# A change to a kernel

A Trainium2 kernel in raw Bass. Each change is traced through the code before it is run; then its result is given, and at the end why.

## The inputs

From the reference program:

~~~python
D_MODEL = 1024
BATCH = 1
SEQ = 512
DEPTH = 1
HEAD_DIM = 64
A_HEADS = 8
A_WIDTH = A_HEADS * HEAD_DIM
DECAY_LORA = 64
ICLR_LORA = 64
GATE_LORA = 160
GN_EPS = 64e-5
B_HEADS = 8
B_WIDTH = B_HEADS * HEAD_DIM
MOBA_BLOCK = 256
MOBA_TOP_K = 3
MOBA_Q_CHUNK = 16
FFN_HIDDEN = ((8 * D_MODEL // 3 + 255) // 256) * 256
RMS_EPS = 1e-6
SHIFT_WIDTH = 3 * A_WIDTH + DECAY_LORA + ICLR_LORA + GATE_LORA
PROJ_WIDTH = SHIFT_WIDTH + 3 * B_WIDTH + 2 * D_MODEL
kernel_name = "hybrid_rwkv7_moba_gated_block"
_drawn_inputs = setup_inputs
def setup_inputs(seed: int = 0) -> dict:
    key = jax.random.key(seed)
    ks = jax.random.split(key, 22)
    L = DEPTH
    f32 = jnp.float32
    def nrm(k, shape, scale):
        return jax.random.normal(k, shape, f32) * scale
    return {
        "x": nrm(ks[0], (BATCH, SEQ, D_MODEL), 1.0),
        "norm_mix_g": 1.0 + nrm(ks[1], (L, D_MODEL), 0.02),
        "w_in": nrm(ks[2], (L, D_MODEL, PROJ_WIDTH), D_MODEL ** -0.5),
        "mu_shift": jax.random.uniform(ks[3], (L, SHIFT_WIDTH), f32),
        "w0": jax.random.uniform(ks[4], (L, A_WIDTH), f32, -6.0, 0.0),
        "w_decay_up": nrm(ks[5], (L, DECAY_LORA, A_WIDTH), 0.5 * DECAY_LORA ** -0.5),
        "a0": nrm(ks[6], (L, A_WIDTH), 0.5),
        "w_iclr_up": nrm(ks[7], (L, ICLR_LORA, A_WIDTH), ICLR_LORA ** -0.5),
        "w_gate_up": nrm(ks[8], (L, GATE_LORA, A_WIDTH), GATE_LORA ** -0.5),
        "k_k": 0.85 + nrm(ks[9], (L, A_WIDTH), 0.05),
        "k_a": 1.0 + nrm(ks[10], (L, A_WIDTH), 0.05),
        "r_k": nrm(ks[11], (L, A_HEADS, HEAD_DIM), 0.1),
        "ln_x_w": 1.0 + nrm(ks[12], (L, A_WIDTH), 0.02),
        "ln_x_b": nrm(ks[13], (L, A_WIDTH), 0.02),
        "w_up_a": nrm(ks[14], (L, A_WIDTH, D_MODEL), A_WIDTH ** -0.5),
        "w_up_b": nrm(ks[15], (L, B_WIDTH, D_MODEL), B_WIDTH ** -0.5),
        "w_o": nrm(ks[16], (L, D_MODEL, D_MODEL), D_MODEL ** -0.5),
        "norm_ffn_g": 1.0 + nrm(ks[17], (L, D_MODEL), 0.02),
        "w_ffn_in": nrm(ks[18], (L, D_MODEL, 2 * FFN_HIDDEN), D_MODEL ** -0.5),
        "w_ffn_out": nrm(ks[19], (L, FFN_HIDDEN, D_MODEL), FFN_HIDDEN ** -0.5),
        "norm_final_g": 1.0 + nrm(ks[20], (D_MODEL,), 0.02),
    }
def setup_inputs(seed=0):
    import zlib
    import numpy as np
    out = dict(_drawn_inputs(seed))
    spreads = {}
    factors = {'norm_mix_g': 3.801,
     'w_decay_up': 7.212,
     'k_k': 27.079,
     'k_a': 3.041,
     'ln_x_w': 61.998,
     'ln_x_b': 59.278,
     'norm_ffn_g': 11.659,
     'norm_final_g': 8.763}
    for name, (base, spread) in spreads.items():
        noise = np.random.default_rng([zlib.crc32(name.encode()), seed]).standard_normal(out[name].shape)
        drawn = base * np.exp(spread * noise) if base else spread * noise
        out[name] = __import__('jax').numpy.asarray(drawn.astype(out[name].dtype))
    for name, factor in factors.items():
        out[name] = (out[name] * factor).astype(out[name].dtype)
    return out
~~~

## The kernel

This version passes the check below. Parts that the changes do not touch are left out, as marked.

~~~python
from contextlib import ExitStack
import concourse.bass as bass
from concourse import mybir
F32 = mybir.dt.float32
F32R = mybir.dt.float32r
U32 = mybir.dt.uint32
ALU = mybir.AluOpType
ACT = mybir.ActivationFunctionType
AX = mybir.AxisListType
P = 128
D = 1024
T = 512
KD = D // P
TT = T // P
HD = 64
# ... lines 16 to 18 left out
GL = 160
GH = GL // 2
F = 2816
FT = F // P
# ... lines 23 to 28 left out
C_WD, C_GD = 1536, 1664
C_Q = 1824
C_KB, C_VB = C_Q + 512, C_Q + 1024
C_GA = C_Q + 1536
C_GB = C_GA + D
U_LORA = 0
U_RKV = 3
U_QK = 15
U_VB = 23
U_GATE = 27
U_UP = 43
U_WO = 51
U_FI = 59
# ... lines 42 to 47 stand in the diff
NSPL = 2
PC = {}
_at = 0
for _n, _k in (("mu", 12), ("mu_wa", 1), ("mu_g", 2), ("w0", 4), ("a0", 4), ("k_k", 4), ("k_a", 4),
               ("r_k", 4), ("ln_w", 4), ("ln_b", 4), ("g_mix", 8), ("g_ffn", 8)):
    PC[_n] = (_at, _k)
    _at += _k
NPAR = _at
def build(nc, x, norm_mix_g, w_in, mu_shift, w0, w_decay_up, a0, w_iclr_up, w_gate_up, k_k, k_a, r_k,
          ln_x_w, ln_x_b, w_up_a, w_up_b, w_o, norm_ffn_g, w_ffn_in, w_ffn_out, norm_final_g, out):
    xd = x[0].rearrange("(t p) d -> p t d", p=P)
    outd = out[0].rearrange("(t p) d -> p t d", p=P)
    w_in, w_up_a, w_up_b, w_o = w_in[0], w_up_a[0], w_up_b[0], w_o[0]
    w_ffn_in, w_ffn_out = w_ffn_in[0], w_ffn_out[0]
    with ExitStack() as ctx:
        at = [(nc.sbuf_base + 31) // 32 * 32]
        top = [0]
        def sb(name, shape, dt=F32):
            t = nc.alloc_sbuf_tensor_at(name, shape, dt, offset=at[0])
            n = 4
            for s in shape[1:]:
                n *= s
            at[0] += (n + 31) // 32 * 32
            top[0] = max(top[0], at[0])
            assert at[0] <= nc.sbuf_usable_end, (name, at[0])
            return t
        def sem(name):
            return ctx.enter_context(nc.semaphore(name))
        PS = ctx.enter_context(nc.psum_tensor("PS", [P, 8, 512], F32))
        ident = sb("ident", [P, P])
        blk1 = sb("blk1", [P, P])
        par = sb("par", [P, NPAR])
        qk_dram = nc.dram_tensor("qk_scratch", (2 * NP_, P, T), F32).ap()
        omka = sb("omka", [P, 4])
        hT_hi = sb("hT_hi", [P, KD, T], F32R)
        hT_lo = sb("hT_lo", [P, KD, T], F32R)
        wraw = sb("wraw", [P, NRAW, 1024])
        w_hi = sb("w_hi", [P, NSPL, 1024], F32R)
# ... lines 86 to 91 stand in the diff
        mixers = at[0]
        at[0] = base
# ... lines 94 to 98 left out
        stage = sb("stage", [P, 2, NP_, T])
        at[0] = mixers
        xt = sb("xt", [P, TT, D])
        xn = sb("xn", [P, TT, D])
        junk = sb("junk", [P, D])
        prow = sb("prow", [P, P])
# ... lines 105 to 171 left out
        mixT_hi = sb("mixT_hi", [P, KD, T], F32R)
        mixT_lo = sb("mixT_lo", [P, KD, T], F32R)
        gmul = sb("gmul", [P, 2, 2, T])
        msum = sb("msum", [P, 2, T])
        at[0] = base
        act_hi = sb("act_hi", [P, FT, T], F32R)
        act_lo = sb("act_lo", [P, FT, T], F32R)
        x2 = sb("x2", [P, TT, D])
        at_gates = at[0]
        sgf = sb("sgf", [P, 2, T])
        gact = sb("gact", [P, 2, T])
# ... lines 183 to 203 stand in the diff
        par_T = sem("par_T")
        par_ready = sem("par_ready")
# ... lines 206 to 210 left out
        xn_ready = sem("xn_ready")
# ... lines 212 to 289 left out
        sgate_ready = sem("sgate_ready")
        gmul_ready = sem("gmul_ready")
# ... lines 292 to 297 stand in the diff
        gact_ready = sem("gact_ready")
        prod_ready = sem("prod_ready")
        acthi_ready = sem("acthi_ready")
        actlo_ready = sem("actlo_ready")
        zT_ready = sem("zT_ready")
        z_T = sem("z_T")
# ... lines 304 to 310 stand in the diff
        def wide(col, n=P):
            return col.unsqueeze(2).to_broadcast([P, col.shape[1], n])
# ... lines 313 to 316 left out
        def unit_width(u):
            return KD * GH if isinstance(u, int) and u in (U_LORA + 1, U_LORA + 2) else 1024
        def shift_bank(u):
# ... lines 320 to 325 stand in the diff
            def start_unit(u, fourth):
                slot = fourth % NRAW
                if not isinstance(u, int) or u >= NRAW:
                    sp.wait_ge(w_lo_ready, u - NRAW + 1)
                return slot
            def load_cols(u, fourth, w, c0, n=P, k0=0):
                slot = start_unit(u, fourth)
                dst = wraw[:, slot, 0:8 * n].rearrange("p (k c) -> p k c", k=8)
                src = w.rearrange("(k p) c -> p k c", p=P)
                for h in range(2):
                    sp.dma_start(dst[:, 4 * h:4 * h + 4, :], src[:, 4 * h:4 * h + 4, bass.ds(c0, n)])\
                      .then_inc(w_loaded[slot], 16)
            def load_rows(u, fourth, w, r0):
                slot = start_unit(u, fourth)
                for h in range(2):
                    sp.dma_start(wraw[:, slot, 512 * h:512 * h + 512],
# ... lines 342 to 347 stand in the diff
            load_cols(U_RKV, U_RKV, w_in, RKV_TILE[0] * P)
            sp.wait_ge(xT_ready, KD)
            sp.dma_start(wupda[0:HD, :], w_decay_up[0]).then_inc(lora_w_loaded, 16)
            sp.dma_start(wupda[HD:P, :], w_iclr_up[0]).then_inc(lora_w_loaded, 16)
            sp.dma_start(wupg[:], w_gate_up[0].rearrange("(h p) c -> p h c", p=GH)).then_inc(lora_w_loaded, 16)
            for j in range(1, 12):
                load_cols(U_RKV + j, U_RKV + j, w_in, RKV_TILE[j] * P)
            def store_qk(n):
                sp.wait_ge(fill_ready, n + 1)
                sp.dma_start(qk_dram[n].rearrange("p (a b) -> p a b", a=NP_), stage[:, n % 2, :, T - P:T])\
                  .then_inc(qk_stored[n % 2], 16)
            for n in range(2 * NP_):
                u = U_QK + n
                load_cols(u, u, w_in, (C_KB if n % 2 else C_Q) + P * (n // 2))
                if n >= 4:
                    store_qk(n - 4)
            for j in range(4):
                u = U_VB + j
                slot = start_unit(u, u)
                for h in range(2):
                    sp.dma_start(wraw[:, slot, 512 * h:512 * h + 512],
# ... lines 369 to 389 stand in the diff
                    dst = wraw[:, slot, :].rearrange("p (k c) -> p k c", k=8)
                    for h, w in enumerate((w_up_a, w_up_b)):
                        sp.dma_start(dst[:, 4 * h:4 * h + 4, :],
                                     w.rearrange("(k p) c -> p k c", p=P)[:, :, bass.ds((4 * i + m) * P, P)])\
                          .then_inc(w_loaded[slot], 16)
            for k in range(KD):
                load_rows(U_WO + k, U_WO + k, w_o, P * k)
            with sp.Fori(0, FT // 2) as i:
                for j in range(2):
                    u = U_FI + 4 * i + 2 * j
                    f = U_FI + 2 * j
                    load_cols(u, f, w_ffn_in, (2 * i + j) * P)
                    load_cols(u + 1, f + 1, w_ffn_in, F + (2 * i + j) * P)
            load_rows(U_FO, U_FO, w_ffn_out, 0)
            with sp.Fori(0, (FT - 2) // 4) as i:
# ... lines 405 to 417 stand in the diff
            def link(ins):
# ... lines 419 to 434 stand in the diff
            link(pool.memset(blk1[:], 0.0))
            pool.memset(blk1[0:HD, 0:HD], 1.0)
            link(pool.memset(blk1[HD:P, HD:P], 1.0))
            pool.memset(ss[:, 2, :], 0.0).then_inc(consts, 1)
            pool.memset(raw[:, :, 0:1], 0.0).then_inc(zeros_ready, 1)
            pool.wait_ge(xT_ready, KD)
            pool.wait_ge(par_ready, 1)
# ... lines 442 to 472 left out
            def keys(c):
# ... lines 474 to 478 left out
                link(pool.tensor_tensor(kk[:], kc, wide(pc("k_k")), ALU.mult))
                pool.tensor_tensor(sq[:], kk[:], kk[:], ALU.mult).then_inc(kkf_sq, 1)
            def factors(c):
# ... lines 482 to 485 left out
                link(pool.tensor_tensor(kp[:], aT[:], wide(pc("k_a")), ALU.mult))
# ... lines 487 to 499 left out
                pool.tensor_tensor(Kt[:], kp[:], En[:], ALU.mult).then_inc(B_K_ready, 1)
# ... lines 501 to 505 left out
                pool.tensor_tensor(kkE_R[:, par_, :, 1, :], r_c, Ep[:], ALU.mult).then_inc(kkE_R_ready, 1)
# ... lines 507 to 515 left out
                pool.tensor_tensor(rk[:], rk[:], wide(pc("r_k")), ALU.mult).then_inc(rk_ready, 1)
# ... lines 517 to 523 left out
            def after_y(c):
# ... lines 525 to 527 left out
                pool.tensor_tensor(ysq, yc[:], yc[:], ALU.mult).then_inc(ysq_ready, 1)
            def after_y2(c):
                pool.wait_ge(yrstd_ready, c + 1)
                pool.tensor_tensor(yT[:].rearrange("p i (two d) -> p two i d", two=2),
                                   yc[:].rearrange("p (two i) d -> p two i d", two=2),
                                   wide(yvar[:], HD).rearrange("p (two i) d -> p two i d", two=2),
                                   ALU.mult).then_inc(yn_ready, 1)
            def after_y3(c):
# ... lines 536 to 539 left out
                pool.tensor_tensor(yT[:], yT[:], gsb[:], ALU.mult).then_inc(ya_ready, 1)
# ... lines 541 to 561 left out
            pool.tensor_scalar(alibi[:, 0, :], dist[:], 0.5, None, ALU.mult).then_inc(alibi_ready, 1)
            pool.tensor_scalar(alibi[:, 1, :], dist[:], 0.25, None, ALU.mult).then_inc(alibi_ready, 1)
# ... lines 564 to 573 left out
        def _(act):
            def split_hi(u, fourth):
                s = fourth % NRAW
                act.wait_ge(w_loaded[s], (u - fourth % NRAW) // NRAW * 32 + 32 if isinstance(u, int)
                            else (u - s) * (32 // NRAW) + 32)
                if not isinstance(u, int) or u >= NSPL:
# ... lines 580 to 599 stand in the diff
                for k in range(KD):
                    act.wait_ge(xT_ready, which * KD + k + 1)
                    if which == 0 and k == 0:
                        act.wait_ge(par_ready, 1)
                    act.activation(hT_hi[:, k, :], PS[:, k, :], ACT.Copy, scale=pc(name, k, 1))\
                       .then_inc(hhi_ready, 1)
            h_hi(0, "g_mix")
            def raw_tile(u):
                act.wait_ge(w_used, u + 1)
                if u >= 2:
                    act.wait_ge(mixed_ready, u - 1)
                act.activation(raw[:, u % 2, 1:T + 1], PS[:, shift_bank(u), :], ACT.Copy).then_inc(raw_ready, 1)
            def lora_inputs():
# ... lines 613 to 615 left out
                act.activation(gdT[:], lmix[0:GH, 1:3, :], ACT.Sigmoid).then_inc(lora_ready, 1)
# ... lines 617 to 641 left out
            def norms(c):
                act.wait_ge(nrm2_ready, c + 1)
                act.activation(rinv[:], rinv[:], ACT.Sqrt).then_inc(nrm_ready, 1)
            def tokens(c):
                for i, (dst, bank) in enumerate(((V_tok, 2), (B_tok, 3), (K_tok, 0))):
# ... lines 647 to 650 left out
                    act.activation(dst[:], PS[:, bank, :], ACT.Copy).then_inc(tok_ready, 1)
# ... lines 652 to 677 left out
            def ystd(c):
                act.wait_ge(yvar_ready, c + 1)
                act.activation(yvar[:], yvar[:], ACT.Sqrt).then_inc(ystd_ready, 1)
# ... lines 681 to 705 left out
            def fill_out(n):
                act.wait_ge(w_used, U_QK + n + 1)
                if n >= 2:
                    act.wait_ge(qk_stored[n % 2], 16 * (n // 2))
                act.activation(stage[:, n % 2, :, T - P:T], cols(1, "p (a b) -> p a b", b=P), ACT.Copy,
# ... lines 711 to 719 stand in the diff
                merge(c, 0, 0)
                merge(c, 0, 1)
                if more:
# ... lines 723 to 725 left out
                if more:
# ... lines 727 to 733 left out
                if more:
                    exps(c + 1)
                for li in range(4, 6):
# ... lines 737 to 748 stand in the diff
            split_hi(U_VB + 3, U_VB + 3)
            ya_hi(TT - 1)
            for j in range(2, 4):
                split_hi(U_VB + j + 2, U_VB + j + 2)
            act.wait_ge(yalo_ready, TT)
            act.wait_ge(w_used, U_VB + 4)
            for t in range(TT):
                act.activation(V_b[:, t, :], PS[:, VB_BANK[t], :], ACT.Copy).then_inc(vb_ready, 1)
            def probs(h, t):
# ... lines 758 to 762 left out
                act.activation(Pr[:, k % 2, 0:n], sc[:, k % 2, 0:n], ACT.Exp, bias=nmax[:, h % 2, t:t + 1],
                               scale=-1.0, accum_out=rsum[:, h % 2, t:t + 1]).then_inc(Pr_ready, 1)
# ... lines 765 to 790 left out
            for k in range(KD):
                act.activation(gates[:, k], gates[:, k], ACT.Sigmoid).then_inc(sgate_ready, 1)
                split_hi(U_UP + k + 2, U_UP + k + 2)
                if k:
                    mix_hi(k - 1)
# ... lines 796 to 804 stand in the diff
                    u = U_FI + 4 * i + 2 * j
                    f = U_FI + 2 * j
                    split_hi(u + 2, f + 2)
                    act.wait_ge(w_used, u + 1)
                    act.activation(sgf[:, j, :], PS[:, 2 * j, :], ACT.Sigmoid).then_inc(sgf_ready, 1)
                    split_hi(u + 3, f + 3)
                    act.wait_ge(prod_ready, 2 * i + j + 3)
                    act.activation(act_hi[:, bass.ds(2 * i + j, 1), :], prod[:, j:j + 1, :], ACT.Copy)\
                       .then_inc(acthi_ready, 1)
# ... lines 814 to 822 stand in the diff
        @block.vector
        def _(dve):
# ... lines 825 to 829 left out
            def split_lo(u, fourth):
                s, q = fourth % NRAW, fourth % NSPL
                dve.wait_ge(w_hi_ready, u + 1)
                n = unit_width(u)
                dve.tensor_tensor(w_lo[:, q, 0:n], wraw[:, s, 0:n], w_hi[:, q, 0:n].bitcast(F32), ALU.subtract)\
                   .then_inc(w_lo_ready, 1)
            def mean_square(which, t):
                k = which * TT + t
# ... lines 838 to 865 stand in the diff
            def shift(u):
                np_, j = P, u % 2
                if u == U_LORA:
                    dst, mu = lmix[:, 0, :], pc("mu_wa")
                elif u < U_RKV:
                    np_ = GH
                    dst, mu = lmix[0:GH, u, :], par[0:GH, PC["mu_g"][0] + u - 1:PC["mu_g"][0] + u]
                else:
                    tile = RKV_TILE[u - U_RKV]
                    dst, mu = rkvT[:, tile, :], pc("mu", tile, 1)
# ... lines 876 to 879 left out
                dve.scalar_tensor_tensor(out=dst, in0=rawd[0:np_, j, :], scalar=mu, in1=raw[0:np_, j, 1:T + 1],
                                         op0=ALU.mult, op1=ALU.add).then_inc(mixed_ready, 1)
# ... lines 882 to 897 left out
            def scores(c):
                for q in range(10):
# ... lines 900 to 903 left out
                    if q < 2:
                        dst = M_ts[:, 4 * odd:4 * odd + 4, :]
                        mask = m_st[:].unsqueeze(1).to_broadcast([P, 4, P])
                        src = cols(q % 4, "p (h t) -> p h t", h=4)
                    else:
                        h = 4 * odd + 2 * ((q - 2) % 4 // 2)
                        dst = (MT_rb if q < 6 else LK_rk)[:, h:h + 2]
                        mask = m_si[:].unsqueeze(1).to_broadcast([P, 2, 2, P])
                        src = cols(q % 4, "p (h k t) -> p h k t", h=2, k=2)
                    dve.copy_predicated(out=dst, mask=mask.bitcast(U32), data=src).then_inc(score_ready, 1)
# ... lines 914 to 924 left out
            def merge(c, li, half):
# ... lines 926 to 928 left out
                if li < 5:
                    dve.tensor_tensor(PR[:, half], w, lmask[:, li + 1, :].unsqueeze(1).to_broadcast([P, 4, P]),
                                      ALU.mult).then_inc(pr_ready, 1)
# ... lines 932 to 939 left out
            def bonus(c):
# ... lines 941 to 943 left out
                dve.tensor_tensor(bonv[:], cols(2, "p (a b) -> p a b", b=P), rkvT[:, 8:12, c * P:(c + 1) * P],
                                  ALU.mult).then_inc(bonv_ready, 1)
            def state(c):
                src = PS[:, 0, 0:256].rearrange("p (a d) -> p a d", d=HD)
                dve.wait_ge(s_mm, c + 1)
                dve.wait_ge(gg_ready, c + 1)
                if c:
                    link(dve.tensor_tensor(S_tmp[:], src, S_sb[:], ALU.add))
                    dve.wait_ge(y_mm, c + 1)
                    dve.tensor_tensor(S_sb[:], S_tmp[:], wide(gg[:], HD), ALU.mult).then_inc(S_ready, 1)
                else:
                    dve.tensor_tensor(S_sb[:], src, wide(gg[:], HD), ALU.mult).then_inc(S_ready, 1)
            def y_centre(c):
# ... lines 957 to 962 left out
                dve.scalar_tensor_tensor(out=yc[:].rearrange("p (a b) d -> p a b d", a=2),
                                         in0=wide(ysum[:], HD).rearrange("p (a b) d -> p a b d", a=2),
                                         scalar=-1.0 / HD, in1=y.rearrange("p a (b d) -> p a b d", d=HD),
                                         op0=ALU.mult, op1=ALU.add).then_inc(yc_ready, 1)
            def y_var(c):
                dve.wait_ge(ysq_ready, c + 1)
                link(dve.tensor_reduce(yvar[:], ysq, AX.X, ALU.add))
                dve.tensor_scalar(yvar[:], yvar[:], 1.0 / HD, GN_EPS, ALU.mult, ALU.add).then_inc(yvar_ready, 1)
# ... lines 971 to 979 left out
            for u in range(N_SHIFT):
                split_lo(u + 2, u + 2)
# ... lines 982 to 987 left out
                if u == 10:
# ... lines 989 to 1001 stand in the diff
                    key_norm(c + 1)
# ... lines 1003 to 1005 left out
                if more:
# ... lines 1007 to 1010 left out
                    ya_lo(c - 1)
# ... lines 1012 to 1026 stand in the diff
            ya_lo(TT - 1)
            for j in range(2, 4):
                split_lo(U_VB + j + 2, U_VB + j + 2)
            def score_bias(h, t):
# ... lines 1031 to 1036 left out
                dve.tensor_tensor_reduce(sc[:, k % 2, 0:w], PS[:, 2 + k % 2, 0:w], alibi[:, h % 2, T - w:T],
                                         1.0, 3e38, ALU.add, ALU.min, nmax[:, h % 2, t:t + 1]).then_inc(sc_ready, 1)
            def attn_out(h):
# ... lines 1040 to 1045 left out
                dve.tensor_tensor(O_sb[:, :, HD * (h % 2):HD * (h % 2) + HD],
                                  PS[:, 6, 0:256].rearrange("p (t d) -> p t d", d=HD), wide(rrec[:, h % 2, :], HD),
                                  ALU.mult).then_inc(O_ready, 1)
# ... lines 1049 to 1055 left out
            for h in range(NH):
                p = h // 2
                for t in range(TT):
# ... lines 1059 to 1061 left out
                    if t % 2:
                        gate_half = TT * h + t
                        split_lo(U_GATE + gate_half // 2 + 2, U_GATE + gate_half // 2 + 2)
                        dve.wait_ge(w_used, U_GATE + gate_half // 2 + 1)
# ... lines 1066 to 1074 left out
            dve.memset(ss[:, 0, 0:1], 0.0).then_inc(gmul_ready, 2)
# ... lines 1076 to 1079 left out
            for k in range(KD):
                split_lo(U_UP + k + 2, U_UP + k + 2)
                dve.wait_ge(sgate_ready, k + 1)
                dve.wait_ge(w_used, U_UP + k + 1)
                dve.tensor_tensor(gmul[:, k % 2], gates[:, k], PS[:, 2 * (k % 2):2 * (k % 2) + 2, :], ALU.mult)\
# ... lines 1085 to 1087 left out
            mix_lo(KD - 1)
            for k in range(KD):
# ... lines 1090 to 1103 stand in the diff
                    u = U_FI + 4 * i + 2 * j
                    f = U_FI + 2 * j
                    k = 2 * i + j
                    split_lo(u + 2, f + 2)
                    dve.wait_ge(sgf_ready, k + 1)
                    dve.tensor_tensor(gact[:, j, :], sgf[:, j, :], PS[:, 2 * j, :], ALU.mult).then_inc(gact_ready, 1)
                    split_lo(u + 3, f + 3)
                    dve.wait_ge(gact_ready, k + 1)
                    dve.wait_ge(w_used, u + 2)
                    dve.tensor_tensor(prod[:, j, :], gact[:, j, :], PS[:, 2 * j + 1, :], ALU.mult)\
                       .then_inc(prod_ready, 1)
                    dve.wait_ge(acthi_ready, k + 1)
                    dve.tensor_tensor(act_lo[:, bass.ds(k, 1), :], prod[:, j:j + 1, :],
                                      act_hi[:, bass.ds(k, 1), :].bitcast(F32), ALU.subtract)\
                       .then_inc(actlo_ready, 1)
# ... lines 1119 to 1140 stand in the diff
                pe.matmul(out_, a_hi, b_hi, start=start, stop=False)
                pe.matmul(out_, a_hi, b_lo, start=False, stop=False)
                return pe.matmul(out_, a_lo, b_hi, start=False, stop=stop)
            def project(u, fourth, bank, width=P, act_=(hT_hi, hT_lo), k0=0, nk=KD, fresh=None):
                q = fourth % NSPL
                for k in range(nk):
                    if fresh is not None:
                        pe.wait_ge(hlo_ready, fresh + k + 1)
                    w = slice((k0 + k) * width, (k0 + k + 1) * width)
                    ins = three(PS[0:width, bank, :], w_hi[:, q, w], w_lo[:, q, w], act_[0][:, k, :],
                                act_[1][:, k, :], k == 0, k == nk - 1)
# ... lines 1152 to 1169 stand in the diff
                    pe.wait_ge(tok_ready, 3 * c)
                else:
# ... lines 1172 to 1213 left out
            def tokens(c):
                cs = slice(c * P, (c + 1) * P)
                for i, (bank, sd) in enumerate(((2, 7), (3, 8), (0, 9))):
                    pe.wait_ge(score_ready, 10 * c + sd)
                    for p in range(NP_):
                        src = (rkvT[:, 8 + p, cs], Bt[:, p, :], Kt[:, p, :])[i]
# ... lines 1220 to 1258 left out
            def fill(c, i, k0, nk):
# ... lines 1260 to 1269 left out
                if k == KD - 1:
                    ins.then_inc(w_used, 1)
# ... lines 1272 to 1342 left out
            for u in range(N_SHIFT):
# ... lines 1344 to 1346 left out
                project(u, u, shift_bank(u), GH if u in (U_LORA + 1, U_LORA + 2) else P, fresh=0 if u == 0 else None)\
                    .then_inc(w_used, 1)
# ... lines 1349 to 1355 left out
            for c in range(TT):
                more = c + 1 < TT
# ... lines 1358 to 1378 left out
            for j in range(4):
# ... lines 1380 to 1391 left out
                ins.then_inc(w_used, 1)
# ... lines 1393 to 1429 left out
            def gate(k):
                n = k // 2
                u = U_GATE + n
                q = u % NSPL
                if k % 2 == 0:
                    take(u)
                    if n >= 2:
                        pe.wait_ge(gates_stored, n - 1)
                    elif n:
                        pe.wait_ge(yT_ready, TT)
                    else:
                        pe.wait_ge(vb_ready, 1)
                for kt in range(4 * (k % 2), 4 * (k % 2) + 4):
                    w = slice(kt * P, (kt + 1) * P)
                    ins = three(PS[:, n % 2, :], w_hi[:, q, w], w_lo[:, q, w], hT_hi[:, kt, :], hT_lo[:, kt, :],
                                kt == 0, kt == KD - 1)
# ... lines 1446 to 1456 stand in the diff
                if k % 8 == 2 and k > 8:
                    out_T(k // 8 - 1)
# ... lines 1459 to 1463 left out
            with pe.Fori(0, KD // 4) as i:
                for m in range(4):
# ... lines 1466 to 1470 left out
                    project(u, U_UP + m, b + 1, act_=(obT_hi, obT_lo), k0=4, nk=4).then_inc(w_used, 1)
            def by_rows(u, fourth, k, start, stop):
# ... lines 1473 to 1479 stand in the diff
                    for h in range(2):
# ... lines 1481 to 1491 stand in the diff
                    for g in range(2):
                        u = U_FI + 4 * i + 2 * j + g
# ... lines 1494 to 1496 left out
                            pe.wait_ge(prod_ready, k + 1)
                        project(u, f, 2 * j + g, fresh=KD if j == g == 0 else None).then_inc(w_used, 1)
# ... lines 1499 to 1512 stand in the diff
            with pe.Fori(0, (FT - 2) // 4) as i:
                for j in range(4):
                    down(U_FO + 1 + 4 * i + j, U_FO + 1 + j, 4 * i + 1 + j, False, False)
            down(U_FO + FT - 1, U_FO + FT - 1, FT - 1, False, True)
            pe.wait_ge(zT_ready, KD)
            for t in range(TT):
                for m in range(KD):
                    ins = pe.transpose(PS[:, 2 * t + m // 4, (m % 4) * P:(m % 4 + 1) * P],
                                       zT[:, m, t * P:(t + 1) * P], ident[:])
                ins.then_inc(z_T, 1)
_INS = ["x", "norm_mix_g", "w_in", "mu_shift", "w0", "w_decay_up", "a0", "w_iclr_up", "w_gate_up", "k_k", "k_a",
# ... lines 1524 to 1539 left out
~~~

## The check

Each version is built for the chip and then run in the instruction-level simulator with its race detector on. The run must end, and the outputs must be finite and agree with the reference within bounds. A version can fail by a data race, a semaphore race, a deadlock, NaN or inf, wrong values, a read of memory that it has not written, or a refusal by the build. The simulator fills memory that was never written with NaN and refuses most reads of bytes that still belong to an earlier tile.

## Change 1, to the kernel above

~~~diff
--- before.py
+++ after.py
@@ -42,6 +42,8 @@
 U_FO = 103
 N_UNITS = U_FO + FT
 N_SHIFT = 15
+WO_ORDER = [2, 3, 0, 1]
+Z_ORDER = [4, 5, 6, 7, 0, 1, 2, 3]
 RKV_TILE = [4, 5, 6, 7, 0, 1, 2, 3, 8, 9, 10, 11]
 VB_BANK = [0, 5, 6, 7]
 NRAW = 4
@@ -86,6 +88,7 @@
         w_lo = sb("w_lo", [P, NSPL, 1024], F32R)
         ss = sb("ss", [P, 3, TT])
         rstd = sb("rstd", [P, 3, TT])
+        warm = sb("warm", [P, 4])
         base = at[0]
         yaT_hi = sb("yaT_hi", [P, NP_, T], F32R)
         yaT_lo = sb("yaT_lo", [P, NP_, T], F32R)
@@ -183,21 +186,23 @@
         prod = sb("prod", [P, 2, T])
         at[0] = at_gates
         gates = sb("gates", [P, KD, 2, T])
+        gfin = sb("gfin", [P, D])
         at[0] = base
         xn2 = sb("xn2", [P, TT, D])
         junk2 = sb("junk2", [P, D])
         at[0] = base
         zT = sb("zT", [P, KD, T])
         x3 = sb("x3", [P, TT, D])
-        gfin = sb("gfin", [P, D])
-        fin = sb("fin", [P, 2, D])
+        fin = sb("fin", [P, TT, D])
         junk3 = sb("junk3", [P, D])
         w_loaded = [sem(f"w_loaded{i}") for i in range(NRAW)]
         w_hi_ready = sem("w_hi_ready")
         w_lo_ready = sem("w_lo_ready")
         w_used = sem("w_used")
         prow_zero = sem("prow_zero")
-        par_loaded = sem("par_loaded")
+        warm_set = sem("warm_set")
+        par_loaded_pool = sem("par_loaded_pool")
+        par_loaded_sp = sem("par_loaded_sp")
         x_loaded = [sem(f"x_loaded{i}") for i in range(TT)]
         lora_w_loaded = sem("lora_w_loaded")
         consts = sem("consts")
@@ -292,6 +297,8 @@
         msum_ready = sem("msum_ready")
         mixhi_ready = sem("mixhi_ready")
         mixlo_ready = sem("mixlo_ready")
+        wo_mm = sem("wo_mm")
+        z_mm_out = sem("z_mm_out")
         x_again = sem("x_again")
         x2_ready = sem("x2_ready")
         sgf_ready = sem("sgf_ready")
@@ -304,7 +311,7 @@
         x3_ready = sem("x3_ready")
         gfin_loaded = sem("gfin_loaded")
         fin_ready = sem("fin_ready")
-        out_done = [sem(f"out_done{i}") for i in range(2)]
+        out_done = sem("out_done")
         def pc(name, i=0, n=None):
             o, k = PC[name]
             return par[:, o + i:o + i + (k if n is None else n)]
@@ -320,6 +327,15 @@
             return 4 + u % 2 if u else 0
         def cols(bank, shape, **k):
             return PS[:, bank, :].rearrange(shape, **k)
+        param_rows = ((mu_shift[0, 0:1536], "mu", P), (mu_shift[0, C_WD:C_WD + P], "mu_wa", P),
+                      (mu_shift[0, C_GD:C_GD + GL], "mu_g", GH), (w0[0], "w0", P), (a0[0], "a0", P),
+                      (k_k[0], "k_k", P), (k_a[0], "k_a", P), (r_k[0].rearrange("h d -> (h d)"), "r_k", P),
+                      (ln_x_w[0], "ln_w", P), (ln_x_b[0], "ln_b", P), (norm_mix_g[0], "g_mix", P),
+                      (norm_ffn_g[0], "g_ffn", P))
+        def load_param(queue, row, loaded):
+            src, name, wdt = row
+            o, k = PC[name]
+            queue.dma_start(prow[o:o + k, 0:wdt], src.rearrange("(r c) -> r c", c=wdt)).then_inc(loaded, 16)
         block = ctx.enter_context(nc.Block())
         @block.sync
         def _(sp):
@@ -342,6 +358,9 @@
                                  w[bass.ds(r0, P), 512 * h:512 * h + 512]).then_inc(w_loaded[slot], 16)
             for t in range(TT):
                 sp.dma_start(xt[:, t, :], xd[:, t, :]).then_inc(x_loaded[t], 16)
+            sp.wait_ge(prow_zero, 1)
+            for r in param_rows[1::2]:
+                load_param(sp, r, par_loaded_sp)
             load_cols(U_LORA, U_LORA, w_in, C_WD)
             for h in range(2):
                 load_cols(U_LORA + 1 + h, U_LORA + 1 + h, w_in, C_GD + GH * h, n=GH)
@@ -369,21 +388,23 @@
                                  w_in[(2 * j + h) * P:(2 * j + h + 1) * P, C_VB:C_VB + AW])\
                       .then_inc(w_loaded[slot], 16)
                 store_qk(4 + j)
+            def load_gates(k, fourth):
+                load_cols(U_GATE + 2 * k, fourth, w_in, C_GA + k * P)
+                load_cols(U_GATE + 2 * k + 1, fourth + 1, w_in, C_GB + k * P)
+            load_gates(0, U_GATE)
             sp.wait_ge(y_mm, TT)
             for i in range(2):
                 sp.wait_ge(qk_stored[i], 16 * NP_)
             for p in range(NP_):
                 sp.dma_start(qkT[:, 2 * p:2 * p + 2, :], qk_dram[2 * p:2 * p + 2].rearrange("n p t -> p n t"))\
                   .then_inc(qk_loaded[p], 16)
+            load_gates(1, U_GATE + 2)
+            with sp.Fori(1, KD // 2) as i:
+                for m in range(2):
+                    load_gates(2 * i + m, U_GATE + 2 * m)
             sp.wait_ge(yalo_ready, TT)
             for t in range(TT):
                 sp.dma_start(x2[:, t, :], xd[:, t, :]).then_inc(x_again, 16)
-            with sp.Fori(0, KD // 2) as i:
-                for m in range(2):
-                    u = U_GATE + 4 * i + 2 * m
-                    f = U_GATE + 2 * m
-                    load_cols(u, f, w_in, C_GA + (2 * i + m) * P)
-                    load_cols(u + 1, f + 1, w_in, C_GB + (2 * i + m) * P)
             with sp.Fori(0, KD // 4) as i:
                 for m in range(4):
                     slot = start_unit(U_UP + 4 * i + m, U_UP + m)
@@ -405,13 +426,12 @@
                 for j in range(4):
                     load_rows(U_FO + 1 + 4 * i + j, U_FO + 1 + j, w_ffn_out, (4 * i + 1 + j) * P)
             load_rows(U_FO + FT - 1, U_FO + FT - 1, w_ffn_out, (FT - 1) * P)
-            sp.wait_ge(w_used, N_UNITS)
+            sp.wait_ge(actlo_ready, FT)
             sp.dma_start(gfin[:], norm_final_g.partition_broadcast(P)).then_inc(gfin_loaded, 16)
             for t in range(TT):
                 sp.wait_ge(fin_ready, t + 1)
-                sp.dma_start(outd[:, t, :], fin[:, t % 2, :]).then_inc(out_done[t % 2], 16)
-            for i in range(2):
-                sp.wait_ge(out_done[i], 16 * TT // 2)
+                sp.dma_start(outd[:, t, :], fin[:, t, :]).then_inc(out_done, 16)
+            sp.wait_ge(out_done, 16 * TT)
         @block.gpsimd
         def _(pool):
             n = [0]
@@ -419,16 +439,11 @@
                 n[0] += 1
                 ins.then_inc(pool_order, 1)
                 pool.wait_ge(pool_order, n[0])
+            pool.memset(warm[:], 1.0).then_inc(warm_set, 1)
             pool.memset(prow[:], 0.0).then_inc(prow_zero, 1)
             pool.wait_ge(prow_zero, 1)
-            rows = ((mu_shift[0, 0:1536], "mu", P), (mu_shift[0, C_WD:C_WD + P], "mu_wa", P),
-                    (mu_shift[0, C_GD:C_GD + GL], "mu_g", GH), (w0[0], "w0", P), (a0[0], "a0", P),
-                    (k_k[0], "k_k", P), (k_a[0], "k_a", P), (r_k[0].rearrange("h d -> (h d)"), "r_k", P),
-                    (ln_x_w[0], "ln_w", P), (ln_x_b[0], "ln_b", P), (norm_mix_g[0], "g_mix", P),
-                    (norm_ffn_g[0], "g_ffn", P))
-            for src, name, wdt in rows:
-                o, k = PC[name]
-                pool.dma_start(prow[o:o + k, 0:wdt], src.rearrange("(r c) -> r c", c=wdt)).then_inc(par_loaded, 16)
+            for r in param_rows[0::2]:
+                load_param(pool, r, par_loaded_pool)
             link(pool.memset(tmpi[:], 1.0))
             link(pool.affine_select(out=ident[:], in_=tmpi[:], compare_op=ALU.is_equal, fill=0.0, base=0,
                                     pattern=[[-1, P]], channel_multiplier=1))
@@ -580,20 +595,24 @@
                     act.wait_ge(w_used, u - NSPL + 1)
                 n = unit_width(u)
                 act.activation(w_hi[:, fourth % NSPL, 0:n], wraw[:, s, 0:n], ACT.Copy).then_inc(w_hi_ready, 1)
-            def squares(src, junk_, which, t, ready):
+            def squares(src, junk_, which, t, ready, tile=None):
+                tile = t if tile is None else tile
                 act.wait_ge(*ready)
                 if which or t:
                     act.wait_ge(ss_ready, which * TT + t)
-                act.activation(junk_[:], src[:, t, :], ACT.Square, accum_out=ss[:, which, t:t + 1])\
+                act.activation(junk_[:], src[:, tile, :], ACT.Square, accum_out=ss[:, which, t:t + 1])\
                    .then_inc(ss_ready, 1)
             def std(k):
                 act.wait_ge(ms_ready, k + 1)
                 act.activation(rstd[:, k // TT, k % TT:k % TT + 1], ss[:, k // TT, k % TT:k % TT + 1], ACT.Sqrt)\
                    .then_inc(std_ready, 1)
+            act.wait_ge(warm_set, 1)
+            act.activation(warm[:, 1:2], warm[:, 0:1], ACT.Sqrt)
             for t in range(TT):
                 squares(xt, junk, 0, t, (x_loaded[t], 16))
-            for t in range(TT):
-                std(t)
+                if t:
+                    std(t - 1)
+            std(TT - 1)
             split_hi(0, 0)
             split_hi(1, 1)
             def h_hi(which, name):
@@ -711,9 +730,6 @@
                                scale=1.0 if n % 2 else -HD ** -0.5).then_inc(fill_ready, 1)
             for c in range(TT):
                 more = c + 1 < TT
-                if c:
-                    split_hi(U_QK + 2 * c, U_QK + 2 * c)
-                    split_hi(U_QK + 2 * c + 1, U_QK + 2 * c + 1)
                 tokens(c)
                 if c:
                     y_affine(c - 1)
@@ -737,12 +753,11 @@
                     merge(c, li, 0)
                     merge(c, li, 1)
                 fill_out(2 * c)
+                split_hi(U_QK + 2 * c + 2, U_QK + 2 * c + 2)
                 gate_out(c)
                 minus_u(c)
                 fill_out(2 * c + 1)
-                if not more:
-                    split_hi(U_VB, U_VB)
-                    split_hi(U_VB + 1, U_VB + 1)
+                split_hi(U_QK + 2 * c + 3, U_QK + 2 * c + 3)
                 ystd(c)
             split_hi(U_VB + 2, U_VB + 2)
             y_affine(TT - 1)
@@ -796,9 +811,10 @@
             mix_hi(KD - 1)
             for k in range(KD):
                 split_hi(U_WO + k + 2, U_WO + k + 2)
-            for t in range(TT):
-                squares(x2, junk2, 1, t, (x2_ready, t + 1))
-                std(TT + t)
+            act.activation(warm[:, 2:3], warm[:, 0:1], ACT.Sqrt)
+            for n, t in enumerate(WO_ORDER):
+                squares(x2, junk2, 1, n, (x2_ready, n + 1), t)
+                std(TT + n)
             h_hi(1, "g_ffn")
             with act.Fori(0, FT // 2) as i:
                 for j in range(2):
@@ -814,9 +830,11 @@
             with act.Fori(0, (FT - 2) // 4) as i:
                 for j in range(4):
                     split_hi(U_FO + 2 + 4 * i + j, U_FO + 2 + j)
-            act.wait_ge(w_used, N_UNITS)
-            for m in range(1, KD, 2):
+            for n in range(1, KD, 2):
+                m = Z_ORDER[n]
+                act.wait_ge(z_mm_out, n + 1)
                 act.activation(zT[:, m, :], PS[:, m, :], ACT.Copy).then_inc(zT_ready, 1)
+            act.activation(warm[:, 3:4], warm[:, 0:1], ACT.Sqrt)
             for t in range(TT):
                 squares(x3, junk3, 2, t, (x3_ready, t + 1))
                 std(2 * TT + t)
@@ -838,28 +856,30 @@
                 dve.wait_ge(ss_ready, k + 1)
                 s = ss[:, which, t:t + 1]
                 dve.tensor_scalar(s, s, 1.0 / D, RMS_EPS, ALU.mult, ALU.add).then_inc(ms_ready, 1)
-            def norm(src, dst, which, t):
+            def norm(src, dst, which, t, tile=None):
+                tile = t if tile is None else tile
                 k = which * TT + t
                 dve.wait_ge(std_ready, k + 1)
                 r = rstd[:, which, t:t + 1]
                 dve.reciprocal(r, r).then_inc(rstd_ready, 1)
                 dve.wait_ge(rstd_ready, k + 1)
                 if dst is not None:
-                    dve.tensor_scalar(dst[:, t, :], src[:, t, :], r, None, ALU.mult).then_inc(xn_ready, 1)
+                    dve.tensor_scalar(dst[:, tile, :], src[:, tile, :], r, None, ALU.mult).then_inc(xn_ready, 1)
             def h_lo(which, name):
                 for k in range(KD):
                     dve.wait_ge(hhi_ready, which * KD + k + 1)
                     dve.scalar_tensor_tensor(out=hT_lo[:, k, :], in0=PS[:, k, :], scalar=pc(name, k, 1),
                                              in1=hT_hi[:, k, :].bitcast(F32), op0=ALU.mult, op1=ALU.subtract)\
                        .then_inc(hlo_ready, 1)
+            for t in range(TT):
+                mean_square(0, t)
+                if t:
+                    norm(xt, xn, 0, t - 1)
+            norm(xt, xn, 0, TT - 1)
             dve.wait_ge(par_T, 1)
-            dve.tensor_copy(par[:], PS[:, 7, 0:NPAR]).then_inc(par_ready, 1)
+            dve.tensor_copy(par[:], PS[:, 7, T - P:T - P + NPAR]).then_inc(par_ready, 1)
             dve.wait_ge(par_ready, 1)
             dve.tensor_scalar(omka[:], pc("k_a"), -1.0, 1.0, ALU.mult, ALU.add).then_inc(omka_ready, 1)
-            for t in range(TT):
-                mean_square(0, t)
-            for t in range(TT):
-                norm(xt, xn, 0, t)
             split_lo(0, 0)
             split_lo(1, 1)
             h_lo(0, "g_mix")
@@ -989,13 +1009,12 @@
                     key_norm2(0)
             for c in range(TT):
                 more = c + 1 < TT
-                if c:
-                    split_lo(U_QK + 2 * c, U_QK + 2 * c)
-                    split_lo(U_QK + 2 * c + 1, U_QK + 2 * c + 1)
                 scores(c)
                 first_merge(c)
                 merge(c, 0, 0)
                 merge(c, 0, 1)
+                if c:
+                    split_lo(U_QK + 2 * c + 1, U_QK + 2 * c + 1)
                 merge(c, 1, 0)
                 merge(c, 1, 1)
                 if more:
@@ -1012,15 +1031,15 @@
                 for li in range(4, 6):
                     merge(c, li, 0)
                     merge(c, li, 1)
+                split_lo(U_QK + 2 * c + 2, U_QK + 2 * c + 2)
                 state_g(c)
                 bonus(c)
                 if more:
                     state(c)
+                else:
+                    split_lo(U_VB + 1, U_VB + 1)
                 y_centre(c)
                 y_var(c)
-                if not more:
-                    split_lo(U_VB, U_VB)
-                    split_lo(U_VB + 1, U_VB + 1)
                 y_rstd(c)
             split_lo(U_VB + 2, U_VB + 2)
             split_lo(U_VB + 3, U_VB + 3)
@@ -1090,14 +1109,19 @@
                 split_lo(U_WO + k + 2, U_WO + k + 2)
             dve.memset(ss[:, 0, 0:1], 0.0).then_inc(prod_ready, 2)
             dve.wait_ge(x_again, 16 * TT)
-            dve.wait_ge(w_used, U_WO + KD)
-            for t in range(TT):
+            for n, t in enumerate(WO_ORDER):
+                if n < TT - 1:
+                    dve.wait_ge(wo_mm, n + 1)
+                else:
+                    dve.wait_ge(w_used, U_WO + KD)
                 dve.tensor_tensor(x2[:, t, :].rearrange("p (a b) -> p a b", a=2),
                                   x2[:, t, :].rearrange("p (a b) -> p a b", a=2), PS[:, 2 * t:2 * t + 2, :],
                                   ALU.add).then_inc(x2_ready, 1)
-            for t in range(TT):
-                mean_square(1, t)
-                norm(x2, xn2, 1, t)
+                if n:
+                    mean_square(1, n - 1)
+                    norm(x2, xn2, 1, n - 1, WO_ORDER[n - 1])
+            mean_square(1, TT - 1)
+            norm(x2, xn2, 1, TT - 1, WO_ORDER[TT - 1])
             h_lo(1, "g_ffn")
             with dve.Fori(0, FT // 2) as i:
                 for j in range(2):
@@ -1119,22 +1143,25 @@
             with dve.Fori(0, (FT - 2) // 4) as i:
                 for j in range(4):
                     split_lo(U_FO + 2 + 4 * i + j, U_FO + 2 + j)
-            dve.wait_ge(w_used, N_UNITS)
-            for m in range(0, KD, 2):
+            for n in range(0, KD, 2):
+                m = Z_ORDER[n]
+                dve.wait_ge(z_mm_out, n + 1)
                 dve.tensor_copy(zT[:, m, :], PS[:, m, :]).then_inc(zT_ready, 1)
+            def finish(t):
+                mean_square(2, t)
+                norm(None, None, 2, t)
+                if t == 0:
+                    dve.wait_ge(gfin_loaded, 16)
+                dve.scalar_tensor_tensor(out=fin[:, t, :], in0=x3[:, t, :], scalar=rstd[:, 2, t:t + 1],
+                                         in1=gfin[:], op0=ALU.mult, op1=ALU.mult).then_inc(fin_ready, 1)
             for t in range(TT):
                 dve.wait_ge(z_T, t + 1)
                 dve.tensor_tensor(x3[:, t, :].rearrange("p (a b) -> p a b", a=2),
                                   x2[:, t, :].rearrange("p (a b) -> p a b", a=2), PS[:, 2 * t:2 * t + 2, :],
                                   ALU.add).then_inc(x3_ready, 1)
-                mean_square(2, t)
-            dve.wait_ge(gfin_loaded, 16)
-            for t in range(TT):
-                norm(None, None, 2, t)
-                if t >= 2:
-                    dve.wait_ge(out_done[t % 2], 16 * (t // 2))
-                dve.scalar_tensor_tensor(out=fin[:, t % 2, :], in0=x3[:, t, :], scalar=rstd[:, 2, t:t + 1],
-                                         in1=gfin[:], op0=ALU.mult, op1=ALU.mult).then_inc(fin_ready, 1)
+                if t:
+                    finish(t - 1)
+            finish(TT - 1)
         @block.tensor
         def _(pe):
             def three(out_, a_hi, a_lo, b_hi, b_lo, start, stop):
@@ -1152,18 +1179,21 @@
                 return ins
             def take(u):
                 pe.wait_ge(w_lo_ready, u + 1)
-            def transposes(which, src):
-                for t in range(TT):
-                    pe.wait_ge(xn_ready, which * TT + t + 1)
+            def transposes(which, src, order):
+                for n, t in enumerate(order):
+                    pe.wait_ge(xn_ready, which * TT + n + 1)
+                    if which == 0 and n == TT - 1:
+                        pe.wait_ge(par_loaded_pool, 16 * len(param_rows[0::2]))
+                        pe.wait_ge(par_loaded_sp, 16 * len(param_rows[1::2]))
+                        pe.transpose(PS[:, 7, T - P:T - P + NPAR], prow[0:NPAR, :], ident[0:NPAR, 0:NPAR])\
+                          .then_inc(par_T, 1)
+                        pe.wait_ge(par_ready, 1)
                     for k in range(KD):
                         ins = pe.transpose(PS[:, k, t * P:(t + 1) * P], src[:, t, k * P:(k + 1) * P], ident[:])
-                        if t == TT - 1:
+                        if n == TT - 1:
                             ins.then_inc(xT_ready, 1)
             pe.wait_ge(consts, 1)
-            pe.wait_ge(par_loaded, 16 * 12)
-            pe.transpose(PS[:, 7, 0:NPAR], prow[0:NPAR, :], ident[0:NPAR, 0:NPAR]).then_inc(par_T, 1)
-            pe.wait_ge(par_ready, 1)
-            transposes(0, xn)
+            transposes(0, xn, range(TT))
             def lora(c):
                 cs = slice(c * P, (c + 1) * P)
                 if c:
@@ -1446,11 +1476,12 @@
                 if k % 2:
                     ins.then_inc(w_used, 1)
             NK = TT * NH
+            gate(0)
             attn_scores(0)
             for k in range(NK):
                 if k + 1 < NK:
                     attn_scores(k + 1)
-                gate(k)
+                    gate(k + 1)
                 probs_T(k)
                 if k:
                     values(k - 1)
@@ -1473,7 +1504,7 @@
                 q = fourth % NSPL
                 take(u)
                 pe.wait_ge(mixlo_ready, k + 1)
-                for t in (2, 3, 0, 1):
+                for n, t in enumerate(WO_ORDER):
                     if k == 0 and t == 0:
                         pe.wait_ge(gmul_ready, KD + 2)
                     ts = slice(t * P, (t + 1) * P)
@@ -1481,11 +1512,13 @@
                         w = slice(512 * h, 512 * h + 512)
                         ins = three(PS[:, 2 * t + h, :], mixT_hi[:, k, ts], mixT_lo[:, k, ts], w_hi[:, q, w],
                                     w_lo[:, q, w], start, stop)
+                    if stop and n < TT - 1:
+                        ins.then_inc(wo_mm, 1)
                 ins.then_inc(w_used, 1)
             for k in range(KD):
                 by_rows(U_WO + k, U_WO + k, k, k == 0, k == KD - 1)
             pe.wait_ge(x2_ready, TT)
-            transposes(1, xn2)
+            transposes(1, xn2, WO_ORDER)
             with pe.Fori(0, FT // 2) as i:
                 for j in range(2):
                     k = 2 * i + j
@@ -1499,14 +1532,17 @@
             def down(u, fourth, k, start, stop):
                 q = fourth % NSPL
                 take(u)
-                for m in (4, 5, 6, 7, 0, 1, 2, 3):
+                for m in Z_ORDER:
                     if start and m == 0:
                         pe.wait_ge(prod_ready, FT + 2)
                     w = slice(m * P, (m + 1) * P)
                     rows = (act_hi[:, k, :], act_lo[:, k, :]) if isinstance(k, int) else \
                         tuple(a[:, bass.ds(k, 1), :].rearrange("p a b -> p (a b)") for a in (act_hi, act_lo))
                     ins = three(PS[:, m, :], w_hi[:, q, w], w_lo[:, q, w], rows[0], rows[1], start, stop)
-                ins.then_inc(w_used, 1)
+                    if stop:
+                        ins.then_inc(z_mm_out, 1)
+                if not stop:
+                    ins.then_inc(w_used, 1)
             pe.wait_ge(actlo_ready, 1)
             down(U_FO, U_FO, 0, True, False)
             pe.wait_ge(actlo_ready, FT)
~~~

### Trace

1. The diff, in order.
- Constants WO_ORDER, Z_ORDER. New `warm` [P,4], 32 B, so `base` moves.
- `gfin` moves behind `gates`; `fin` becomes TT deep. `par_loaded` is split in two, `out_done` becomes one; `warm_set`, `wo_mm`, `z_mm_out` are new.
- Parameter DMAs are shared by SP and Pool.
- SP: gate units 27, 28 load before the `y_mm` wait, the rest before the x2 reload; `gfin` loads at `actlo_ready` FT.
- ACT: warm Sqrts, interleaved std, QK splits moved.
- DVE: norm before par, moved splits, interleaved x2 and final norms.
- PE: par transpose in bank 7 columns 384.., `gate(k+1)`, `wo_mm`, `z_mm_out`.

2. Space, in bytes. ident 512, blk1 512, par (NPAR 59, 236) 256, omka 32, hT 32768, wraw 16384, w_hi and w_lo 16384, ss and rstd 128, warm 32: 67008. Then act 90112, x2 16384, gates 32768, gfin 4096: 210368. The Trainium skill gives about 208 KiB usable, 212992, so 2624 remain for `nc.sbuf_base`, whose value is not printed. Probably it fits. Other layouts, apart from the last with its deeper `fin`, grow by 32 B only, their sums being left out.

3. Parameters. `prow_zero` 1 is awaited by both queues before six DMAs each; PE awaits 96 on both. Could the shared count be met early? No: 96 is the full total of each. PE also has `consts` for `ident`.

4. Does moving par create a cycle? PE reaches the par transpose after `xn_ready` 4. DVE gives that in norm(3), before its `par_T` wait. PE then waits `par_ready`, which DVE gives next. Bank 7: tiles 0..2 fill columns 0..383, par takes 384..442, and tile 3 overwrites 384..511 only after the DVE read. ACT awaits `par_ready` at k 0. No cycle and no bank meeting.

5. Interleaved first norm. ACT: sq0, sq1, std0, sq2, std1, sq3, std2, std3. DVE: ms0, ms1, norm0, ms2, norm1, ms3, norm2, norm3. ms1 needs ss_ready 2 (sq1); norm0 needs std0, which needs ms_ready 1. norm2 needs std2, after sq3. All resolve.

6. QK splits. ACT: c=0 gives 17, 18; c=1 19, 20; c=3 23, 24. DVE: c=0 17; c=1 18, 19; c=2 20, 21; c=3 22, 23, 24. Same ascending order, then 25 on both. split_hi(17) wants `w_used` 16, already awaited by fill_out(0); split_hi(18) wants 17, awaited by fill_out(1). PE unit 18 wants w_lo_ready 19, now after merge(1,0,1). Could PE need it earlier? Both fills are evacuated from bank 1 by `cols(1, ...)`, and fill_out(2) follows merges 4 and 5 on ACT, so a correct unit 18 fill comes after it; that PE wait is left out.

7. DVE now waits on split_hi(2c+17) before `state_g(c)`, and on split_hi(24) before `y_centre(3)`. Would PE need state_g or y_centre to finish those fills? ACT places fill_out(2c) before gate_out, and fill_out(7) before ystd. The PE order there is left out; this stays an open risk, with no printed dependence from the fill back to DVE.

8. SP loads in that stretch. Load 21 wants w_lo_ready 18; load 22 wants 19; load 23 wants 20, then store_qk(4) wants fill_ready 5; load 24 wants 21; load 26 wants 23. fill_out(6) wants qk_stored[0] 48, stores 0, 2, 4, and store 4 follows load 23, whose unit 19 is split at the end of c=1. fill_out(7) wants store 5, after load 24, needing unit 20, split early in c=2. No cycle.

9. Gate loads. Units 27, 28 want w_lo_ready 24, 25, given in c=3 by units 23 and 24. Then y_mm, qk_stored, qkT. Units 29, 30 next; the Fori from 1: i=1, m=0 gives u=31 with fourth 27, both slot 3; m=1 gives 33 with 29, both slot 1; the last unit is 42. The x2 reload keeps `yalo_ready` TT and is only later; DVE still awaits `x_again`.

10. gate(k+1). gate(0) takes unit 27 and awaits `vb_ready` 1, so bank 0 has been read; ACT reaches that from w_used 27 without later PE work. gate(2) uses bank 1 behind `yT_ready`. gate(2m) at trip 2m-1 wants gates_stored m-1, made in DVE trip 2m-3, whose scores PE issued already. At a head's end: values(4h+3) is issued at trip 4h+4, before gate(4h+6), which wants DVE trip 4h+3. The last is gate(31) at k=30.

11. W_O. The last row unit goes t=2, 3, 0, 1. `wo_mm` 1 comes on the h=1 matmul of t=2, so banks 4, 5 are finished; the Trainium skill states that matmuls complete in program order. DVE reads 4, 5 while PE writes 6, 7. For n=3 it awaits w_used 59. PE transposes only after `x2_ready` 4.

12. Does early xn2 or junk2 hit live mixT? xn2 covers base..+16384, exactly yaT, whose last readers are the UP matmuls. junk2 covers +16384..20480. mixT's offset is left out. Only row 7 is still read at `wo_mm` 1; hitting it would need a mixT start about 2 to 6 KiB above base, inside yaT, which is live while mixT is first written. Indices: ss slot n, tile t; norm uses `WO_ORDER[n - 1]`, and transposes count xn_ready by n in the same order.

13. Down phase. z_mm_out n+1 means bank Z_ORDER[n] is complete. DVE copies 4, 6, 0, 2 and ACT 5, 7, 1, 3: all eight. zT overwrites act_hi rows 0..7, while the last unit reads row 21 (43008 up). Earlier units are done by in-order completion. The last unit no longer raises `w_used`; the printed waits for N_UNITS are all removed. x3 and fin follow z_T, after every down matmul.

14. gfin. It sits at base+139264, behind gates, touching neither sgf, gact nor prod; actlo_ready 22 follows all gate and mix work. It needs no act bytes to be free. fin has four slots, and out_done is awaited only at the full 64.

15. Final norms. DVE: add0, add1, finish(0), add2, finish(1), and so on. ACT std(8) wants ms_ready 9, from finish(0), which stands behind z_T 2 on PE, independent of DVE, and waits for ss_ready 9 from the squares that ACT runs before std(8). Closed.

16. Warm: the memset is awaited by `warm_set`; columns 1, 2, 3 are each written once. Legal fp32 SBUF operands.

17. Weighing: no fault on the printed lines. The riskiest new access is the zT copy over act_hi during the last unit, closed by `act.wait_ge(z_mm_out, n + 1)` and its DVE twin with the row offsets. Remaining risks are a deadlock from step 7 and the 2624 B margin. The forecast is a pass.

Verdict before the run: it passes the check (chance of passing: 85 in 100).

### Result

The version passed the check.

## Why change 1 passed

A near version failed with a data race:

~~~text
RaceCondition: Single-core race (core 0)
WRITE(x3_146) without proper synchronization with prior op WRITE(gfin_144) that updates gfin_loaded to 16, but this WRITE only waited on gfin_loaded >= 0. The prior op is SDMA packets on HWDGE queue of SP (qSPDynamicHW) engines 0,1,2,3,4,5,6,7,8,9,10,11,12,13,14,15 (#279 on engine 0).
Prior Instruction I-579 :  SP DMACopy wait:S[actlo_ready]>=22 out=[dt.float32@gfin_144_set:[[1024, 128], [1, 1024]]] in=[dt.float32@in_norm_final_g_dram_set:[[0, 128], [1, 1024]]] queue=qSPDynamicHW mode=Copy oob_is_err=True cce_op=AluOpType.bypass single_packet=False ant_dge_precooked=True  update:S[gfin_loaded]+=16
[cut]
~~~

From that version to this one:

~~~diff
--- before.py
+++ after.py
@@ -187,8 +187,8 @@
         at[0] = at_gates
         gates = sb("gates", [P, KD, 2, T])
+        gfin = sb("gfin", [P, D])
         at[0] = base
         xn2 = sb("xn2", [P, TT, D])
         junk2 = sb("junk2", [P, D])
-        gfin = sb("gfin", [P, D])
         at[0] = base
         zT = sb("zT", [P, KD, T])
~~~

The easiest place to break was the home of `gfin` once its load starts at `sp.wait_ge(actlo_ready, FT)`, before the down phase ends. Here `gfin` follows `gates`, at base + 90112 + 16384 + 32768 = base+139264. That is clear of `act_hi`, `act_lo`, `x2`, `zT`, `x3` and `fin`.

In the near version `gfin` followed `junk2`, at base+20480 to 24576. `x3` starts at base+16384, so its tile 1 covers exactly those bytes. DVE adds tile 1 before `finish(0)` reaches `dve.wait_ge(gfin_loaded, 16)`. The message says this: the `x3_146` write "only waited on gfin_loaded >= 0" against the DMA that waits `actlo_ready` at 22. It does not name the tile; tile 1 follows from the offsets. Even with that wait, the add would have overwritten `gfin` before its use. The same bytes are `act_hi` rows 10 and 11.

In the earlier kernel `gfin` stood after `x3`, and its load waited `sp.wait_ge(w_used, N_UNITS)`. The rule comes from the code's offsets and the message: a DMA's bytes need proper synchronization with that DMA, here a wait on its semaphore, before another engine writes them. The Trainium skill adds that DMA data has landed only at the full increment of 16.

On a chip. No chip run of this version is shown, and a pass in the simulator leaves that open.

The trace in hindsight. The forecast was right. Step 14 decided it: it put `gfin` at base+139264 and noted it "needs no act bytes to be free". It did not name the `x3` overlap that another placement would bring. Step 12 is false in "about 2 to 6 KiB above base": a `mixT_hi` start from 0 to 6144 bytes would also meet `xn2` tile 3 or `junk2`; the live `yaT` still excludes it. The sum of 210368 in step 2 recounts correctly, and the build settles the open 2624 B margin. The simulator run ended, so the deadlock doubt of step 7 is settled for it. Steps 6, 7, 10 and 12 leaned on left-out lines: the PE fill order, the `gates_stored` increments and the offset of `mixT_hi`.

To carry over. When a load is moved earlier than the end of the phase whose memory it shares, add up the byte range of its target and compare it with every buffer read or written until the loaded data is last used, including buffers of the next phase laid from the same base.
